# Branch-weight tiles of the gate phase addressed through the existing four-slot raw and low-part weight views

A Trainium2 kernel in raw Bass, reviewed for correctness before it was run.

## The reference

~~~python
import functools
import jax
import jax.numpy as jnp
from jax import lax
import numpy as np
D_MODEL = 1024
BATCH = 1
SEQ = 512
DEPTH = 1
DEC_BATCH = 8
DEC_SEQ = 8
PAST_LEN = 4096
PAGE_SIZE = 128
HEAD_DIM = 64
N_HEADS_A = 8
WIDTH_A = N_HEADS_A * HEAD_DIM
MOBA_BLOCK = 256
MOBA_TOPK = 3
Q_CHUNK = 128
N_HEADS_B = 8
WIDTH_B = N_HEADS_B * HEAD_DIM
D_DECAY_LORA = 64
D_AAA_LORA = 64
D_GATE_LORA = 128
RWKV_PROJ = 3 * WIDTH_B + D_DECAY_LORA + D_AAA_LORA + D_GATE_LORA
PROJ_W = 3 * WIDTH_A + RWKV_PROJ + 2 * D_MODEL
D_FF = 2816
CONV_W = 3
RMS_EPS = 1e-6
GN_EPS = 64e-5
SPLIT_IN = (WIDTH_A, 2 * WIDTH_A, 3 * WIDTH_A, 3 * WIDTH_A + RWKV_PROJ)
SPLIT_B = (WIDTH_B, 2 * WIDTH_B, 3 * WIDTH_B, 3 * WIDTH_B + D_DECAY_LORA, 3 * WIDTH_B + D_DECAY_LORA + D_AAA_LORA)
kernel_name = 'hybrid_moba_rwkv7_convffn_step'
def rmsnorm(x, g):
    xf = x.astype(jnp.float32)
    y = xf * lax.rsqrt(jnp.mean(xf * xf, axis=-1, keepdims=True) + RMS_EPS)
    return (y * g.astype(jnp.float32)).astype(x.dtype)
def moba_prompt(q, k, v):
    B, S, H, Dh = q.shape
    f32 = jnp.float32
    scale = Dh ** -0.5
    nb = -(-S // MOBA_BLOCK)
    pad = ((0, 0), (0, nb * MOBA_BLOCK - S), (0, 0), (0, 0))
    kb = jnp.pad(k, pad).reshape(B, nb, MOBA_BLOCK, H, Dh)
    vb = jnp.pad(v, pad).reshape(B, nb, MOBA_BLOCK, H, Dh)
    n_sel = min(MOBA_TOPK, nb - 1)
    n_chunk = S // Q_CHUNK
    hix = jnp.arange(H)[:, None, None]
    if n_sel > 0:
        kmean = jnp.mean(kb.astype(f32), axis=2)
        gate = jnp.einsum('bshd,bjhd->bhsj', q.astype(f32), kmean)
        past = jnp.arange(nb)[None, :] < (jnp.arange(S) // MOBA_BLOCK)[:, None]
        _, sel = lax.top_k(jnp.where(past, gate, -jnp.inf), n_sel)
    def chunk_fn(bc):
        b = bc // n_chunk
        q0 = (bc % n_chunk) * Q_CHUNK
        blk = q0 // MOBA_BLOCK
        qc = lax.dynamic_slice_in_dim(q[b], q0, Q_CHUNK, axis=0)
        k_own = kb[b, blk]
        v_own = vb[b, blk]
        qpos = q0 % MOBA_BLOCK + jnp.arange(Q_CHUNK)
        causal = jnp.arange(MOBA_BLOCK)[None, :] <= qpos[:, None]
        l_own = jnp.einsum('qhd,khd->hqk', qc, k_own).astype(f32) * scale
        l_own = jnp.where(causal[None], l_own, -jnp.inf)
        if n_sel == 0:
            p = jax.nn.softmax(l_own, axis=-1)
            o = jnp.einsum('hqk,khd->qhd', p, v_own.astype(f32))
        else:
            sel_c = lax.dynamic_slice_in_dim(sel[b], q0, Q_CHUNK, axis=1)
            k_g = kb[b][sel_c, :, hix]
            v_g = vb[b][sel_c, :, hix]
            l_sel = jnp.einsum('qhd,hqjkd->hqjk', qc, k_g).astype(f32) * scale
            valid = jnp.arange(n_sel) < blk
            l_sel = jnp.where(valid[None, None, :, None], l_sel, -jnp.inf)
            n_g = n_sel * MOBA_BLOCK
            p = jax.nn.softmax(jnp.concatenate([l_sel.reshape(H, Q_CHUNK, n_g), l_own], axis=-1), axis=-1)
            o = (jnp.einsum('hqjk,hqjkd->qhd', p[..., :n_g].reshape(H, Q_CHUNK, n_sel, MOBA_BLOCK), v_g.astype(f32))
                 + jnp.einsum('hqk,khd->qhd', p[..., n_g:], v_own.astype(f32)))
        return o.astype(q.dtype)
    out = lax.map(chunk_fn, jnp.arange(B * n_chunk))
    return out.reshape(B, S, H, Dh)
def moba_sample(q, k, v, cache_k, cache_v, page_table):
    DB, T, H, Dh = q.shape
    f32 = jnp.float32
    scale = Dh ** -0.5
    past_len = page_table.shape[1] * PAGE_SIZE
    ppb = MOBA_BLOCK // PAGE_SIZE
    c = past_len // MOBA_BLOCK
    n_sel = min(MOBA_TOPK, c)
    own_start = c * MOBA_BLOCK
    n_oc = past_len - own_start
    qf = q.astype(f32)
    parts = []
    if n_sel > 0:
        k_full = cache_k[page_table[:, :c * ppb]].astype(f32).reshape(DB, c, MOBA_BLOCK, H, Dh)
        kmean = jnp.mean(k_full, axis=2)
        gate = jnp.einsum('bthd,bjhd->bhtj', qf, kmean)
        _, sel = lax.top_k(gate, n_sel)
        logical = sel[..., None] * ppb + jnp.arange(ppb)
        phys = page_table[jnp.arange(DB)[:, None, None, None, None], logical]
        hix = jnp.arange(H)[None, :, None, None, None]
        k_g = cache_k[phys, :, hix].reshape(DB, H, T, n_sel * MOBA_BLOCK, Dh)
        v_g = cache_v[phys, :, hix].reshape(DB, H, T, n_sel * MOBA_BLOCK, Dh)
        parts.append((jnp.einsum('bthd,bhtkd->bhtk', qf, k_g.astype(f32)), v_g, 'bhtk,bhtkd->bthd'))
    if n_oc > 0:
        pages = page_table[:, own_start // PAGE_SIZE:]
        k_oc = cache_k[pages].reshape(DB, n_oc, H, Dh)
        v_oc = cache_v[pages].reshape(DB, n_oc, H, Dh)
        parts.append((jnp.einsum('bthd,bkhd->bhtk', qf, k_oc.astype(f32)), v_oc, 'bhtk,bkhd->bthd'))
    causal = jnp.tril(jnp.ones((T, T), dtype=bool))
    l_new = jnp.where(causal, jnp.einsum('bthd,bshd->bhts', qf, k.astype(f32)), -jnp.inf)
    parts.append((l_new, v, 'bhts,bshd->bthd'))
    probs = jax.nn.softmax(jnp.concatenate([lp for lp, _, _ in parts], axis=-1) * scale, axis=-1)
    cuts = [int(s) for s in np.cumsum([lp.shape[-1] for lp, _, _ in parts])[:-1]]
    out = jnp.zeros((DB, T, H, Dh), f32)
    for pr, (_, vals, spec) in zip(jnp.split(probs, cuts, axis=-1), parts):
        out = out + jnp.einsum(spec, pr, vals.astype(f32))
    return out.astype(q.dtype)
def rwkv7_branch(pb, prev_row, s0, mu, w0, w2, a0, a2, g2, k_k, k_a, r_k, lnx_g, lnx_b):
    B, T, _ = pb.shape
    f32 = jnp.float32
    H, N = N_HEADS_B, HEAD_DIM
    prev = jnp.concatenate([prev_row[:, None, :].astype(pb.dtype), pb[:, :-1]], axis=1)
    xm = pb + (prev - pb) * mu
    r, k, v, wd, ad, gd = jnp.split(xm, SPLIT_B, axis=-1)
    logw = -jax.nn.softplus(-(w0 + jnp.tanh(wd) @ w2).astype(f32)) - 0.5
    decay = jnp.exp(-jnp.exp(logw))
    a = jax.nn.sigmoid((a0 + ad @ a2).astype(f32))
    g = jax.nn.sigmoid(gd) @ g2
    hd = lambda t: t.astype(f32).reshape(B, T, H, N)
    r, k, v, decay, a = hd(r), hd(k), hd(v), hd(decay), hd(a)
    kk = k * k_k.astype(f32).reshape(H, N)
    kk = kk / jnp.maximum(jnp.linalg.norm(kk, axis=-1, keepdims=True), 1e-12)
    k = k * (1.0 + (a - 1.0) * k_a.astype(f32).reshape(H, N))
    def step(S, inp):
        r_t, w_t, k_t, v_t, a_t, b_t = inp
        sa = jnp.einsum('bhij,bhj->bhi', S, a_t)
        S = S * w_t[:, :, None, :] + sa[..., None] * b_t[:, :, None, :] + v_t[..., None] * k_t[:, :, None, :]
        return S, jnp.einsum('bhij,bhj->bhi', S, r_t)
    tm = lambda t: jnp.swapaxes(t, 0, 1)
    s_fin, y = lax.scan(step, s0.astype(f32), (tm(r), tm(decay), tm(k), tm(v), tm(-kk), tm(kk * a)))
    y = tm(y)
    mean = jnp.mean(y, axis=-1, keepdims=True)
    var = jnp.mean(jnp.square(y - mean), axis=-1, keepdims=True)
    yn = (y - mean) * lax.rsqrt(var + GN_EPS) * lnx_g.astype(f32).reshape(H, N) + lnx_b.astype(f32).reshape(H, N)
    bonus = jnp.sum(r * k * r_k.astype(f32), axis=-1, keepdims=True) * v
    out = (yn + bonus).reshape(B, T, WIDTH_B).astype(pb.dtype) * g
    return out, s_fin, pb[:, -1]
def trunk_layer(x, attend, shift_prev, wkv0, conv_prev, ln1_g, w_in, w_br_a, mu, w0, w2, a0, a2, g2,
                k_k, k_a, r_k, lnx_g, lnx_b, w_br_b, w_o, ln2_g, w_up, conv_w, conv_b, w_down):
    B, T, _ = x.shape
    xn = rmsnorm(x, ln1_g)
    qa, ka, va, pb, gates = jnp.split(xn @ w_in, SPLIT_IN, axis=-1)
    heads = lambda t: t.reshape(B, T, N_HEADS_A, HEAD_DIM)
    qa, ka, va = heads(qa), heads(ka), heads(va)
    y_a = attend(qa, ka, va).reshape(B, T, WIDTH_A) @ w_br_a
    y_b, wkv_new, shift_new = rwkv7_branch(pb, shift_prev, wkv0, mu, w0, w2, a0, a2, g2, k_k, k_a, r_k, lnx_g, lnx_b)
    y_b = y_b @ w_br_b
    g_a, g_b = jnp.split(jax.nn.sigmoid(gates), 2, axis=-1)
    h = x + (g_a * y_a + g_b * y_b) @ w_o
    u = rmsnorm(h, ln2_g) @ w_up
    uc = jnp.concatenate([conv_prev.astype(u.dtype), u], axis=1)
    cv = conv_b
    for i in range(CONV_W):
        cv = cv + uc[:, i:i + T] * conv_w[i]
    val, gt = jnp.split(cv, 2, axis=-1)
    out = h + (jax.nn.silu(gt) * val) @ w_down
    return out, (ka, va, wkv_new, shift_new, uc[:, -(CONV_W - 1):])
def setup_inputs(seed: int = 0) -> dict:
    key = jax.random.key(seed)
    ks = jax.random.split(key, 32)
    f32 = jnp.float32
    nrm = lambda k, shape, s: jax.random.normal(k, shape, f32) * s
    L = DEPTH
    n_pages = PAST_LEN // PAGE_SIZE
    n_used = DEC_BATCH * n_pages
    n_pool = n_used + max(1, n_used // 4)
    page_table = jax.random.permutation(ks[4], n_pool)[:n_used].reshape(DEC_BATCH, n_pages).astype(jnp.int32)
    return {
        'x_prompt': nrm(ks[0], (BATCH, SEQ, D_MODEL), 1.0),
        'x_sample': nrm(ks[1], (DEC_BATCH, DEC_SEQ, D_MODEL), 1.0),
        'cache_k': nrm(ks[2], (L, n_pool, PAGE_SIZE, N_HEADS_A, HEAD_DIM), 1.0),
        'cache_v': nrm(ks[3], (L, n_pool, PAGE_SIZE, N_HEADS_A, HEAD_DIM), 1.0),
        'page_table': page_table,
        'state_wkv': nrm(ks[5], (L, DEC_BATCH, N_HEADS_B, HEAD_DIM, HEAD_DIM), 0.3),
        'state_tshift': nrm(ks[6], (L, DEC_BATCH, RWKV_PROJ), 1.0),
        'state_conv': nrm(ks[7], (L, DEC_BATCH, CONV_W - 1, 2 * D_FF), 1.0),
        'ln1_g': 1.0 + nrm(ks[8], (L, D_MODEL), 0.02),
        'w_in': nrm(ks[9], (L, D_MODEL, PROJ_W), D_MODEL ** -0.5),
        'w_br_a': nrm(ks[10], (L, WIDTH_A, D_MODEL), WIDTH_A ** -0.5),
        'mu': jax.random.uniform(ks[11], (L, RWKV_PROJ), f32),
        'w0': jax.random.uniform(ks[12], (L, WIDTH_B), f32, -5.0, 1.0),
        'w2': nrm(ks[13], (L, D_DECAY_LORA, WIDTH_B), 0.1),
        'a0': nrm(ks[14], (L, WIDTH_B), 0.1),
        'a2': nrm(ks[15], (L, D_AAA_LORA, WIDTH_B), D_AAA_LORA ** -0.5),
        'g2': nrm(ks[16], (L, D_GATE_LORA, WIDTH_B), D_GATE_LORA ** -0.5),
        'k_k': 0.85 + nrm(ks[17], (L, WIDTH_B), 0.05),
        'k_a': 1.0 + nrm(ks[18], (L, WIDTH_B), 0.05),
        'r_k': nrm(ks[19], (L, N_HEADS_B, HEAD_DIM), 0.1),
        'lnx_g': 1.0 + nrm(ks[20], (L, WIDTH_B), 0.02),
        'lnx_b': nrm(ks[21], (L, WIDTH_B), 0.01),
        'w_br_b': nrm(ks[22], (L, WIDTH_B, D_MODEL), WIDTH_B ** -0.5),
        'w_o': nrm(ks[23], (L, D_MODEL, D_MODEL), D_MODEL ** -0.5),
        'ln2_g': 1.0 + nrm(ks[24], (L, D_MODEL), 0.02),
        'w_up': nrm(ks[25], (L, D_MODEL, 2 * D_FF), D_MODEL ** -0.5),
        'conv_w': nrm(ks[26], (L, CONV_W, 2 * D_FF), CONV_W ** -0.5),
        'conv_b': nrm(ks[27], (L, 2 * D_FF), 0.01),
        'w_down': nrm(ks[28], (L, D_FF, D_MODEL), D_FF ** -0.5),
        'lnf_g': 1.0 + nrm(ks[29], (D_MODEL,), 0.02),
    }
def reference(x_prompt, x_sample, cache_k, cache_v, page_table, state_wkv, state_tshift, state_conv,
              ln1_g, w_in, w_br_a, mu, w0, w2, a0, a2, g2, k_k, k_a, r_k, lnx_g, lnx_b, w_br_b, w_o,
              ln2_g, w_up, conv_w, conv_b, w_down, lnf_g):
    bp = x_prompt.shape[0]
    hp, hs = x_prompt, x_sample
    new_p, new_s = [], []
    for l in range(DEPTH):
        lw = (ln1_g[l], w_in[l], w_br_a[l], mu[l], w0[l], w2[l], a0[l], a2[l], g2[l], k_k[l], k_a[l],
              r_k[l], lnx_g[l], lnx_b[l], w_br_b[l], w_o[l], ln2_g[l], w_up[l], conv_w[l], conv_b[l], w_down[l])
        zero_shift = jnp.zeros((bp, RWKV_PROJ), x_prompt.dtype)
        zero_wkv = jnp.zeros((bp, N_HEADS_B, HEAD_DIM, HEAD_DIM), jnp.float32)
        zero_conv = jnp.zeros((bp, CONV_W - 1, 2 * D_FF), x_prompt.dtype)
        hp, st_p = trunk_layer(hp, moba_prompt, zero_shift, zero_wkv, zero_conv, *lw)
        attend_s = functools.partial(moba_sample, cache_k=cache_k[l], cache_v=cache_v[l], page_table=page_table)
        hs, st_s = trunk_layer(hs, attend_s, state_tshift[l], state_wkv[l], state_conv[l], *lw)
        new_p.append(st_p)
        new_s.append(st_s)
    y_prompt = rmsnorm(hp, lnf_g)
    y_sample = rmsnorm(hs, lnf_g)
    k_prompt, v_prompt, wkv_prompt, tshift_prompt, conv_prompt = [jnp.stack(z) for z in zip(*new_p)]
    k_sample, v_sample, wkv_sample, tshift_sample, conv_sample = [jnp.stack(z) for z in zip(*new_s)]
    return (y_prompt, y_sample, k_prompt, v_prompt, wkv_prompt, tshift_prompt, conv_prompt,
            k_sample, v_sample, wkv_sample, tshift_sample, conv_sample)
_drawn_inputs = setup_inputs
def setup_inputs(seed=0):
    import zlib
    import numpy as np
    out = dict(_drawn_inputs(seed))
    spreads = {}
    factors = {'lnx_g': 8.0,
     'lnx_b': 37.854,
     'ln2_g': 2.866,
     'conv_b': 7.903,
     'lnf_g': 8.538,
     'cache_k': 3.331,
     'cache_v': 3.204}
    for name, (base, spread) in spreads.items():
        noise = np.random.default_rng([zlib.crc32(name.encode()), seed]).standard_normal(out[name].shape)
        drawn = base * np.exp(spread * noise) if base else spread * noise
        out[name] = jnp.asarray(drawn.astype(out[name].dtype))
    for name, factor in factors.items():
        out[name] = (out[name] * factor).astype(out[name].dtype)
    return out
~~~

## The kernel before

This version read memory that it had not written, or went out of bounds:

~~~text
RuntimeError: Attempt to read data for sbuf tensor buffer16_at29440 (id: 39) accessed memory that's potentially conflicting with
  - buffer73_at29440 (line 225, 
~~~

Parts that the change does not touch are left out, as marked.

~~~python
from contextlib import ExitStack
import numpy as np
import concourse.bass as bass
from concourse import mybir
F32 = mybir.dt.float32
F32R = mybir.dt.float32r
I32 = mybir.dt.int32
ALU = mybir.AluOpType
ACT = mybir.ActivationFunctionType
AX = mybir.AxisListType
P = 128
D = 1024
KT = D // P
SEQ = 512
DB, DT = 8, 8
NS = DB * DT
T = SEQ + NS
HALF = T // 2
HD = 64
HP = 4
WA = 512
NPB = 1792 // P
NG = D // P
DFF = 2816
NF = DFF // P
PAST = 4096
PAGE = 128
NPG = PAST // PAGE
BLK = 256
NBLK = PAST // BLK
PAIRS = DB // 2
PER = NBLK + 1
STEPS = PAIRS * PER
FILLS = PAIRS * NBLK
RING = 3
OPS = 24
UNITS = 16
SAMPLE_POS = 7
CHUNK_STAGES = 17
SAMPLE_STAGES = 21
STAGES = CHUNK_STAGES * (SEQ // 64) + SAMPLE_STAGES
IN_ORDER = [8, 9, 10, 11, 24, 16, 17, 18, 19, 25, 12, 13, 14, 15, 20, 21, 22, 23] + list(range(8))
NV, NR, NQ = 4, 14, 8
TOPK = 3
C = 64
NCH = SEQ // C
SCALE = HD ** -0.5
NEG = -1e30
BIG = 1e30
EPS = 1e-6
GN_EPS = 64e-5
EM05 = float(np.exp(-0.5))
LEVELS = 6
SAMPLE_LEVELS = 3
ARENA = 52944
ALIGN = 8
W_GATE = 26
W_OUT = W_GATE + 3 * NG
W_UP = W_OUT + KT
W_DOWN = W_UP + 2 * NF
KH = NF // 2
PV = {}
# ... lines 63 to 67 left out
NPV = _at
CV = {}
# ... lines 70 to 75 left out
NCV = _at
# ... lines 77 to 188 left out
    return chunk_at, unit_at
CHUNK_AT, UNIT_AT = layout()
LAST_UNIT = max(i for i, part in UNIT_AT)
SAMPLE_END = max(i for (i, part), n in CHUNK_AT.items() if n < SAMPLE_POS * CHUNK_STAGES + SAMPLE_STAGES)
LAST_CHUNK = max(i for i, part in CHUNK_AT)
def fill_behind(i):
    return next(f for f in range(FILLS) if fill_step(f) - RING >= i)
EARLY_T = (NCH - 1) * C
LATE_T = T - EARLY_T
EARLY_AT = {(max(i for (i, part), n in CHUNK_AT.items() if n < SAMPLE_POS * CHUNK_STAGES) + 1 + k, 2): k for k in range(10)}
LATE_AT = {(LAST_CHUNK + 1 + k // 2, 2 * (k % 2)): k for k in range(7)}
STATES_IN, STATES_OUT, X_IN, GATES_IN = (fill_behind(i + 1) for i in (LAST_UNIT, SAMPLE_END, SAMPLE_END + 1, LAST_CHUNK))
GATE_AT = {(STEPS - 4, 2): (0, 0, 3), (STEPS - 3, 0): (0, 3, 4), (STEPS - 3, 2): (0, 4, 7), (STEPS - 2, 0): (0, 7, 8), (STEPS - 2, 2): (1, 0, 3),
           (STEPS - 1, 0): (1, 3, 4), (STEPS - 1, 2): (1, 4, 8)}
def gate_products(c, s):
    if s < 2:
        return 4 * c - 1 + s if c else 1 + s
    return 4 * c + (8 - s if c + 1 < NG else 6 - s)
def gate_tile(c, s):
    return 3 * c + s
def unit_of(u):
    return u // 4, u % 4
def build(nc, xin, kvcache, pages, s0t, sshift, sconv, pvec, consts, lora, w_in, w_br, w_o, w_up, w_down,
          yT, kT_out, v_out, vs_out, wkvp, tsh_out, conv_out, wkvs):
    ctx = ExitStack()
    with ctx:
        with nc.sbuf_tensor("below_ptab", [P, ARENA], F32), nc.sbuf_tensor("ptab", [1, DB * NPG], I32) as ptab:
            pass
        placed = [0]
        def view(at, *shape, dtype=F32):
            placed[0] += 1
            n = int(np.prod(shape))
            assert at + n <= ARENA and at % ALIGN == 0, (at, n)
            with ExitStack() as scope:
                if at:
                    scope.enter_context(nc.sbuf_tensor(f"before{placed[0]}", [P, at], F32))
                v = scope.enter_context(nc.sbuf_tensor(f"buffer{placed[0]}_at{at}", [P, n], dtype))[:, :]
            if len(shape) == 2:
                return v.rearrange("p (a b) -> p a b", a=shape[0])
            if len(shape) == 3:
                return v.rearrange("p (a b c) -> p a b c", a=shape[0], b=shape[1])
            return v
        def split_view(at, *shape):
            return view(at, *shape, dtype=F32R)
        xh, xl = split_view(37760, KT, T), split_view(4608, KT, T)
        xh1 = split_view(17920, KT, T)
        wh1 = [split_view(22528 + 1024 * i, KT, P) for i in range(2)]
        wl = [split_view(9216 + 1024 * i, KT, P) for i in range(4)]
        wh = [split_view(a, KT, P) for i, a in enumerate((42368, 43392, 10368))]
        wbh = [wh[2], split_view(36608, KT, P)]
        wbl = [split_view(a, KT, P) for a in (29440, 30464)]
        wrb = [view(a, KT, P) for a in (29440, 30464)]
        wvh = [view(25088 + 2048 * i, 2, KT, P, dtype=F32R) for i in range(2)]
        wvl = [view(9216 + 2048 * i, 2, KT, P, dtype=F32R) for i in range(2)]
        xlg = split_view(32000, KT, T)
        wlg = [split_view(27392 + 1024 * i, KT, P) for i in range(4)]
        oah, oal = split_view(4608, HP, T), split_view(13312, HP, T)
        ybh, ybl = split_view(6912, HP, T), split_view(15616, HP, T)
        mh, ml = split_view(22528, KT, T), split_view(17920, KT, T)
        wuh = [split_view(13312 + 1024 * i, KT, P) for i in range(2)]
        hhl = split_view(18176, NF, T)
        WD_AT = (15360, 9216, 10624, 12032)
        wdh = [split_view(a, KH, P) for a in (16768, 37760, 39168, 40576)]
        wdl = [split_view(a, KH, P) for a in WD_AT]
        ps = ctx.enter_context(nc.psum_tensor("ps", [P, 8, 512], F32))
        def sem(name):
            return ctx.enter_context(nc.semaphore(name))
        def sems(name, n):
            return [sem(f"{name}{i}") for i in range(n)]
        x = view(0, KT, T)
        x0 = view(32000, KT, T)
        xn = view(4608, KT, T)
        wr = [view(9216 + 1024 * i, KT, P) for i in range(4)]
        kvring = [view(a, 4, 2 * WA) for a in (17920, 4608, 8704)]
        oa = view(13312, HP, T)
        yb = view(15616, HP, T)
        ub = [view(13312 + 600 * i, 600) for i in range(2)]
        df = view(13312 + 1200, 600)
        qf, kf = view(13312, HP, T), view(0, HP, T)
        tmp = [view(37760 + T * i, T) for i in range(8)]
        knr = view(43392, T)
        dsq = view(34304, HP, T)
        wrg = [view(27392 + 1024 * i, KT, P) for i in range(4)]
        s0 = view(0, HP, DB, 64)
        ex = [view(2048 + 512 * i, DB, 64) for i in range(4)]
        vp = view(2304, 4, WA)
        vsm = view(42368, WA)
        rw = view(25088, 20, T)
        R, K, V, AL, BE = (rw[:, 4 * i:4 * i + 4, :] for i in range(5))
        wad = view(36608, T)
        gd = view(36608 + T, T)
        aa = view(37760, 2, HP, C)
        mm1 = view(38272, 2, HP, C)
        mkv = view(38784, 2, HP, C)
        bk = view(39296, 2, HP, C)
        tt = view(39808, 2, HP, C)
        amt = view(40320, LEVELS - 1, HP, C)
        xx = view(41600, HP, C)
        ww = view(41856, HP, C)
        uu = view(42112, HP, C)
        pr = view(42880, 2, SEQ)
        prT = [view(a, 4, P) for a in (12800, 43904)]
        BASE = 44784
# ... lines 292 to 332 left out
        EARLY = len(spare)
        hhh = [split_view(a, T) for a in spare + [4608 + T * i for i in range(NF - EARLY)]]
        sqa = [view(37760, T), view(15616, T), view(30848, T)]
        sqs = [[view(a, T) for a in b] for b in ((38336, 38912), (16192, 16768), (31456, 32064))]
        HALVES = [(0, 0), (1, 0), (0, 1), (1, 1)] + [(c, h) for c in range(2, KT) for h in range(2)]
# ... lines 338 to 394 left out
        kv_fill = sems("kv_fill", RING)
        w_a, w_g, w_u, w_d = sems("w_in", 4), sems("w_gate", 3), sems("w_up", 4), sems("w_down", 4)
        w_hi, w_lo, xh_ready, xs_even, xs_odd, hh_hi, hh_lo, yb_split, oa_split, st_stored = (sem(n) for n in (
            "w_hi", "w_lo", "xn_hi", "xn_lo_even", "xn_lo_odd", "hh_hi", "hh_lo", "yb_split", "oa_split", "state_stored"))
# ... lines 399 to 417 left out
        gn_mm, gn_dev, gn_sq, gn_rt, gn_nm, gn_aff, gn_out, yb_hi = (sem(n) for n in (
            "gn_mm", "gn_deviation", "gn_sq", "gn_rt", "gn_normed", "gn_affine", "gn_out", "yb_hi"))
        ga_mm, m_done, ga_sig, gn_rc = sem("gate_mm"), sem("m_done"), sem("gate_sigmoid"), sem("gn_inverse")
        ga_free = sems("gate_free", 4)
        o_mm, h_done = sem("o_mm"), sem("h_done")
# ... lines 423 to 427 left out
        N_STORES = 8
        block = ctx.enter_context(nc.Block())
        @block.sync
        def _(e):
# ... lines 432 to 450 left out
                w_tile(n)
            e.wait_ge(v_evac, 10)
            e.dma_start(v_out, vp[:, :, :]).then_inc(stored, 16)
            e.dma_start(vs_out, vsm[0:NS, :]).then_inc(stored, 16)
            for n in range(14, NV + NR + NQ):
                w_tile(n)
            e.wait_ge(tsh_done, NPB)
            e.dma_start(tsh_out, tsh[:, :, :]).then_inc(stored, 16)
            e.wait_ge(s_c1, 64)
            def fill(f):
                p, j = f // NBLK, f % NBLK
                found = [nc.values_load_multi_w_load_instructions(
                    ptab[0:1, (2 * p + s) * NPG + 2 * j:(2 * p + s) * NPG + 2 * j + 2], engines=(mybir.EngineType.SP,),
                    min_val=0, max_val=kvcache.shape[0] - 1)[1] for s in range(2)]
                if f >= RING:
                    e.wait_ge(sa_pv, fill_step(f - RING) + 1)
                elif f == 0:
                    e.wait_ge(p_tile, NR + NQ)
                for s in range(2):
                    for a, pg in enumerate(found[s]):
                        e.dma_start(kvring[slot_of(f)][:, 2 * s + a, :],
                                    kvcache[bass.ds(pg, 1)].rearrange("o p n -> p (o n)")).then_inc(kv_fill[slot_of(f)], 16)
            for f in range(FILLS):
                if f == STATES_IN:
                    e.wait_ge(at_oe, UNITS)
                    e.wait_ge(k_stored, 16)
                    e.wait_ge(stored, 48)
                    e.dma_start(s0[:, :, :, :].rearrange("p a b c -> p (a b c)"), s0t).then_inc(s_s0, 16)
                elif f == STATES_OUT:
                    e.wait_ge(ss_st, HP)
                    e.dma_start(wkvs, s0[:, :, :, :].rearrange("p a b c -> p (a b c)")).then_inc(ws_stored, 16)
                elif f == X_IN:
                    e.wait_ge(ws_stored, 16)
                    e.dma_start(x[:, :, :], xin).then_inc(s_x[0], 16)
                elif f == GATES_IN:
                    e.wait_ge(st_ready, NCH + 1)
                    e.dma_start(wkvp, st[:, :, :].rearrange("p a b -> p (a b)")).then_inc(st_stored, 16)
                    for s in range(2):
                        e.dma_start(wrg[s], w_in[26 + 8 * s]).then_inc(w_g[s], 16)
                    e.dma_start(wrg[2], w_br[0]).then_inc(w_g[2], 16)
                fill(f)
                if f == 2:
                    e.wait_ge(qk_out, 2 * HP)
                    e.dma_start(kT_out, kf[:, :, :]).then_inc(k_stored, 16)
            for c in range(1, NG):
                for s in range(2):
                    e.wait_ge(ga_mm, gate_products(c - 1, s))
                    e.dma_start(wrg[s], w_in[c + (26 + 8 * s)]).then_inc(w_g[s], 16)
                if c > 1:
                    e.wait_ge(ga_mm, gate_products(c - 2, 2))
                e.dma_start(wrb[c % 2], w_br[c]).then_inc(w_g[2], 16)
            for i in range(KT):
                if i < 4:
                    e.wait_ge(ga_mm, gate_products(*((NG - 1, 0), (NG - 1, 1), (NG - 2, 2), (NG - 1, 2))[i]))
                elif i >= 4:
                    e.wait_ge(o_mm, i - 3)
                e.dma_start(wrg[i % 4], w_o[i]).then_inc(w_a[i % 4], 16)
            def up_tiles(it):
                for s in range(4):
                    if it == 0:
                        e.wait_ge(o_mm, (1, 6, 6, 1)[s])
                    else:
                        e.wait_ge(up_mm, it * 4 + (s - 3))
                    e.dma_start(wr[s], tile_of(w_up, it * 2 + (s // 2 + NF * (s % 2)))).then_inc(w_u[s], 16)
            up_tiles(0)
            e.wait_ge(o_mm, KT)
            e.dma_start(scv[:, :, :], sconv).then_inc(s_s0, 16)
            for it in range(1, NF // 2):
                up_tiles(it)
            for i, (c, h) in enumerate(HALVES):
                if 1 <= i < 4:
                    e.wait_ge(up_mm, 2 * NF - 3 + i)
                elif i >= 4:
                    e.wait_ge(dn_mm, i - 3)
                e.dma_start(wd[i % 4], w_down[c][:, h * KH:(h + 1) * KH, :]).then_inc(w_d[i % 4], 16)
            e.wait_ge(up_cp, 2 * NF)
            e.dma_start(conv_out, cvo[:, :, :]).then_inc(stored, 16)
            for i in range(4):
                e.wait_ge(xn_ready, 2 * (i + 1))
                e.dma_start(yT[:, 2 * i:2 * i + 2, :], xn[:, 2 * i:2 * i + 2, :]).then_inc(stored, 16)
            e.wait_ge(k_stored, 16)
            e.wait_ge(ws_stored, 16)
            e.wait_ge(st_stored, 16)
            e.wait_ge(stored, 16 * N_STORES)
        @block.tensor
        def _(e):
            def split_product(outs, w, act, start, stop):
                wh_, wl_ = w
                for i, (lhs, rhs) in enumerate(((wh_, act[0]), (wh_, act[1]), (wl_, act[0]))):
                    for out, cols in outs:
                        ins = e.matmul(out, lhs, rhs[:, cols], start=(start and i == 0), stop=(stop and i == 2))
                return ins
            def halves_of(b):
                return [(ps[:, 2 * b + h, 0:HALF], slice(h * HALF, (h + 1) * HALF)) for h in range(2)]
            def padded_of(b):
                return [(ps[:, 2 * b, 0:256], slice(0, 256)), (ps[:, 2 * b + 1, 0:320], slice(256, T))]
            def project(outs, w, act, nk, done, k0=0, start=True, stop=True, a0=0, act_ready=None):
                for k in range(nk):
                    if act_ready is not None:
                        act_ready(a0 + k)
                    i = split_product(outs, (w[0][:, k0 + k, :], w[1][:, k0 + k, :]), (row_of(act[0], a0 + k), row_of(act[1], a0 + k)),
                                      start and k == 0, stop and k == nk - 1)
                i.then_inc(done, 1)
# ... lines 554 to 635 left out
            for m_ in range(NR + NQ):
# ... lines 637 to 641 left out
                else:
                    e.wait_ge(qk_out, m_ - NR - 1)
                project((padded_of if m_ < NR else halves_of)(m_ % 2), (wh1[m_ % 2], wl[m_ % 4]), xs1, KT, p_tile)
                if 2 <= m_ < 6:
                    lora_part(m_ - 2)
# ... lines 647 to 868 left out
            def chunk_stage(n):
# ... lines 870 to 878 left out
                else:
                    (chunk_w, chunk_u, chunk_y)[k - 14](c)
            def early_sums(hp, w, act):
                e.matmul(ps[:, 3 + hp % 2, 0:EARLY_T], w, act[:, 0:EARLY_T], start=True, stop=True).then_inc(gn_mm, 1)
            def early_norm(k):
                pair_ = range(2 * (k % 2), 2 * (k % 2) + 2)
# ... lines 885 to 932 left out
                        i = e.matmul(late(4)[:, hp, :], g2[:, hp * P:(hp + 1) * P], gd[:, EARLY_T:T], start=True, stop=True)
                    i.then_inc(gn_mm, 1)
            def end_work(i, part):
                if (i, part) in EARLY_AT:
                    early_norm(EARLY_AT[i, part])
                if (i, part) in LATE_AT:
                    late_norm(LATE_AT[i, part])
                if (i, part) in GATE_AT:
                    gate_part(0, *GATE_AT[i, part])
            def gate_part(c, s, k0, k1):
                if k0 == 0:
                    e.wait_ge(w_lo, W_GATE + gate_tile(c, s) + 1)
                    if c:
                        e.wait_ge(ga_free[s], c)
                    else:
                        e.wait_ge(gn_nm, HP + 1)
                for k in range(k0, k1):
                    if c == 0 and s == 0:
                        xn_split(1)(k)
                    i = split_product(halves_of(s), (wh[s][:, k, :], wlg[s][:, k, :]), (xh[:, k, :], xlg[:, k, :]), k == 0, k == KT - 1)
                if k1 == KT:
                    i.then_inc(ga_mm, 1)
            qk_step(0)
            for i in range(STEPS):
                if i:
                    turn_step(i)
                chunk_stage(CHUNK_AT.get((i, 0)))
                end_work(i, 0)
                attention(UNIT_AT.get((i, 1)))
                chunk_stage(CHUNK_AT.get((i, 1)))
                if i == 0:
                    turn_step(i)
                pv_step(i)
                if i + 1 < STEPS:
                    qk_step(i + 1)
                chunk_stage(CHUNK_AT.get((i, 2)))
                end_work(i, 2)
                if i > PER and i % PER == 11:
                    out_turn(i // PER - 1)
                attention(UNIT_AT.get((i, 3)))
                chunk_stage(CHUNK_AT.get((i, 3)))
            def branches(c):
                e.wait_ge(w_lo, W_GATE + gate_tile(c, 2) + 1)
                for s, act in ((3, (ybh, ybl)), (2, (oah, oal))):
                    if c:
                        e.wait_ge(ga_free[s], c)
                    else:
                        e.wait_ge((oa_split, yb_split)[s - 2], (2, HP)[s - 2])
                        if s == 3:
                            e.wait_ge(sa_oo, PAIRS + 1)
                    project(halves_of(s), (wbh[c % 2], wbl[c % 2]), act, HP, ga_mm, k0=HP * (s - 2))
            for c in range(NG):
                if c + 1 < NG:
                    gate_part(c + 1, 0, 0, KT)
                    if c == 0:
                        out_turn(PAIRS - 1)
                    gate_part(c + 1, 1, 0, KT)
                branches(c)
            for i in range(KT):
                e.wait_ge(w_lo, W_OUT + i + 1)
                if i == 0:
                    e.wait_ge(ga_free[0], NG)
                elif i < 3:
                    e.wait_ge(ga_free[i], NG)
                else:
                    e.wait_ge(h_done, i - 2)
                project(halves_of(i % 3), (wh[i % 3], wlg[i % 4]), (mh, ml), KT, o_mm,
                        act_ready=(lambda k: e.wait_ge(m_done, k + 1)) if i == 0 else None)
            for q in range(2 * NF):
                s = q % 4
                e.wait_ge(w_lo, W_UP + q + 1)
                if q < 3:
                    e.wait_ge(h_done, (7, 8, 6)[q])
                elif q == 3:
                    e.wait_ge(ms_ready, 2)
                else:
                    e.wait_ge(up_ev, q - 3)
                project(padded_of(s), (wuh[s % 2], wl[s]), xs, KT, up_mm, act_ready=xn_split(2) if q == 0 else None)
                if q == 0:
                    e.wait_ge(ga_free[3], NG)
                    square_sums(1)
            for i, (c, h) in enumerate(HALVES):
                e.wait_ge(w_lo, W_DOWN + i + 1)
                if h == 0:
                    if c < 3:
                        e.wait_ge(up_ev, 2 * NF - 3 + c)
                    else:
                        e.wait_ge(y_done, c - 2)
                project(halves_of(c % 3), (wdh[i % 4], wdl[i % 4]), (hhh, hhl), KH, dn_mm, start=(h == 0), stop=(h == 1),
                        a0=KH * h, act_ready=(lambda k: e.wait_ge(hh_lo, k + 1)) if c == 0 else None)
            e.wait_ge(up_ev, 2 * NF)
            square_sums(2)
        @block.scalar
        def _(e):
            def square_part(n, k):
                if k >= 3:
                    e.wait_ge(sq_sum, 6 * n + k - 2)
                e.activation(sqs[n][k % 2] if k else sqa[n], (x if n else x0)[:, k, :], ACT.Square).then_inc(sq_ready, 1)
            def root(n):
                e.wait_ge(ms_ready, n + 1)
                e.activation(rs, rs, ACT.Sqrt).then_inc(rt_ready, 1)
            def w_split(hi, raw, arrived, n):
                e.wait_ge(arrived, n)
                e.activation(hi[:, :, :], raw, ACT.Copy).then_inc(w_hi, 1)
            def w_next(n):
                hi = wvh[n // 2][:, n % 2] if n < NV else wh1[n % 2]
                w_split(hi, wr[n % 4], w_a[n % 4], 16 * (n // 4 + 1))
            e.wait_ge(own["attn"], 1)
            e.activation(rin[:, 0:1], ub[0][:, 0:1], ACT.Copy)
# ... lines 1042 to 1174 left out
            def end_work(i, part):
# ... lines 1176 to 1178 left out
                    late_norm(LATE_AT[i, part])
                if part == 2 and LAST_CHUNK < i <= LAST_CHUNK + KT // 2:
                    e.wait_ge(s_x[0], 32)
                    e.wait_ge(st_ready, NCH + 1)
                    for k in range(2 * (i - LAST_CHUNK) - 2, 2 * (i - LAST_CHUNK)):
                        e.activation(xh[:, k, :], x[:, k, :], ACT.Copy, scale=pcol("ln1", k)).then_inc(xh_ready, 1)
                if part == 2 and i in (STEPS - 5, STEPS - 4):
                    s = i - STEPS + 5
                    if s:
                        e.wait_ge(gn_mm, 3 * HP + 4)
                    w_split(wh[s], wrg[s], w_g[s], 16)
                if (i, part) == (STEPS - 3, 2):
                    e.wait_ge(sa_pv, STEPS - 2)
                    e.activation(oah[:, :, 0:SEQ], oa[:, :, 0:SEQ], ACT.Copy).then_inc(oa_hi, 1)
                if (i, part) == (STEPS - 2, 2):
                    e.wait_ge(sa_pv, STEPS - 1)
                    e.wait_ge(gn_out, HP + 1)
                    for hp in range(HP):
                        e.activation(ybh[:, hp, :], yb[:, hp, :], ACT.Copy).then_inc(yb_hi, 1)
                if (i, part) == (STEPS - 1, 0):
                    w_split(wh[2], wrg[2], w_g[2], 16)
            exp_step(0)
            for i in range(STEPS):
                pt_out(i)
                attention(UNIT_AT.get((i - 1, 3)))
                chunk_copies(CHUNK_AT.get((i, 0)))
                end_work(i, 0)
                chunk_copies(CHUNK_AT.get((i, 1)))
                attention(UNIT_AT.get((i, 1)))
                o_out(i)
                if i + 1 < STEPS:
                    exp_step(i + 1)
                chunk_copies(CHUNK_AT.get((i, 2)))
                end_work(i, 2)
                chunk_copies(CHUNK_AT.get((i, 3)))
                if i > PER and i % PER == 2:
                    weights(i // PER - 1)
            weights(PAIRS - 1)
            def gate_sigmoid(c, s):
                e.wait_ge(ga_free[s], c + 1)
                e.activation(gt[c % 2][s], gt[c % 2][s], ACT.Sigmoid).then_inc(ga_sig, 1)
            for c in range(NG):
                for s in range(2):
                    gate_sigmoid(c, s)
                    if c + 1 < NG:
                        w_split(wh[s], wrg[s], w_g[s], 16 * (c + 2))
                if c == 0:
                    e.wait_ge(sa_ot, PAIRS)
                    e.wait_ge(st_stored, 16)
                if c + 1 < NG:
                    w_split(wbh[(c + 1) % 2], wrb[(c + 1) % 2], w_g[2], 16 * (c + 2))
            def h_out(c):
                e.wait_ge(h_done, c + 1)
                e.activation(xh[:, c, :], x[:, c, :], ACT.Copy, scale=pcol("ln2", c)).then_inc(xh_ready, 1)
                square_part(1, c)
            for i in range(KT):
                if i < 3:
                    e.wait_ge(ga_mm, gate_products(*((NG - 1, 0), (NG - 1, 1), (NG - 2, 2))[i]))
                else:
                    e.wait_ge(o_mm, i - 2)
                w_split(wh[i % 3], wrg[i % 4], w_a[i % 4], 16 * (i // 4 + 1 + (7, 7, 6, 6)[i % 4]))
                if i >= 3:
                    h_out(i - 3)
            w_split(wuh[0], wr[0], w_u[0], 16)
            h_out(KT - 3)
            h_out(KT - 2)
            w_split(wuh[1], wr[1], w_u[1], 16)
            h_out(KT - 1)
            root(1)
            def hh_split(j):
                e.wait_ge(up_h, j + 1)
                e.activation(hhh[j], hh[:, j, :], ACT.Copy).then_inc(hh_hi, 1)
            for q in range(2 * NF):
                s, j = q % 4, q // 2
                col = j + NF * (q % 2)
                e.wait_ge(up_ev, q + 1)
                e.wait_ge(up_st, q + 1)
                if q >= 4:
                    e.wait_ge(up_h, j - 1)
                e.activation(cc[s], cu[s][:, 2:594], ACT.Identity, bias=pcol("cb", col), scale=pcol("cw2", col)).then_inc(up_c0, 1)
                n = q + 2
                if n < 2 * NF:
                    w_split(wuh[n % 2], wr[n % 4], w_u[n % 4], 16 * (n // 4 + 1))
                else:
                    w_split(wdh[n - 2 * NF], wd[n - 2 * NF], w_d[n - 2 * NF], 16)
                if q % 2:
                    e.wait_ge(up_cv, q + 1)
                    e.activation(cc[s], cc[s], ACT.Silu).then_inc(up_si, 1)
                elif 1 <= j <= EARLY:
                    hh_split(j - 1)
            for j in range(EARLY, NF):
                hh_split(j)
            for i in range(2, 2 * KT + 4):
                if i < 2 * KT:
                    w_split(wdh[i % 4], wd[i % 4], w_d[i % 4], 16 * (i // 4 + 1))
                if i >= 4 and HALVES[i - 4][1]:
                    c = HALVES[i - 4][0]
                    e.wait_ge(y_done, c + 1)
                    square_part(2, c)
            root(2)
        @block.gpsimd
        def _(e):
            def w_split(n, lo, raw, hi):
                e.wait_ge(w_hi, n + 1)
                e.tensor_tensor(lo[:, :, :], raw, hi[:, :, :], ALU.subtract).then_inc(w_lo, 1)
            def w_next(n):
                if n < NV:
                    w_split(n, wvl[n // 2][:, n % 2], wr[n % 4], wvh[n // 2][:, n % 2])
                else:
                    w_split(n, wl[n % 4], wr[n % 4], wh1[n % 2])
            def square_sum(n, k):
                e.wait_ge(sq_ready, n * KT + k + 1)
                if k > 1:
                    e.wait_ge(sq_sum, 6 * n + k - 1)
                e.tensor_tensor(sqa[n], sqa[n], sqs[n][k % 2], ALU.add).then_inc(sq_sum, 1)
            def last_rows(m_):
                e.wait_ge(u_ready, m_ + 1)
                e.tensor_copy(tsh[:, IN_ORDER[NV + m_] - 12, :], ub[m_ % 2][:, 512:593].rearrange("p (b n) -> p b n", n=9)[:, :, 0]).then_inc(tsh_done, 1)
            def decayed(hp):
                up_to = tmp[4 * (hp % 2) + 2]
                e.wait_ge(pr_b, hp + 1)
                e.wait_ge(pr_exp, 2 * hp + 2)
                e.tensor_copy(lc[:, hp, 0:8], up_to[:, 0:SEQ].rearrange("p (c n) -> p c n", n=C)[:, :, C - 1])
                e.tensor_copy(lc[:, hp, 8:16], up_to[:, SEQ:T].rearrange("p (c n) -> p c n", n=DT)[:, :, DT - 1])
                e.tensor_tensor(R[:, hp, :], R[:, hp, :], up_to, ALU.mult).then_inc(pr_r, 1)
            for n in range(6):
                w_next(n)
            for m_ in range(NR + NQ):
                if m_ < NR:
                    last_rows(m_)
                if m_ + 2 < NR + NQ:
                    w_next(NV + m_ + 2)
                if m_ in (15, 17, 19):
                    decayed((m_ - 15) // 2)
                elif m_ == 18:
                    e.wait_ge(qk_out, HP)
                    e.tensor_copy(qks[:, 0:HP, :], qf[:, :, SEQ:T]).then_inc(qks_done, 1)
            e.wait_ge(qk_out, 2 * HP)
            e.tensor_copy(qks[:, HP:2 * HP, :], kf[:, :, SEQ:T]).then_inc(qks_done, 1)
            decayed(HP - 1)
            def stage(n):
                e.wait_ge(ch_ev, n * 5 + 1)
                if n:
                    e.wait_ge(ch_x, products(chunk_of(n)))
                for l in range(LEVELS - 1):
                    i = e.tensor_tensor(amt[:, l, :, :], aa[:, 1, :, :], mone("lvl", 128 + 64 * l), ALU.mult)
                i.then_inc(ch_amt, 1)
            for n in range(NCH + 1):
                stage(n)
            for n in range(3 * NG):
                c, s = n // 3, n % 3
                if s < 2:
                    w_split(W_GATE + n, wlg[s], wrg[s], wh[s])
                else:
                    w_split(W_GATE + n, wbl[c % 2], wrb[c % 2], wbh[c % 2])
            for i in range(KT):
                w_split(W_OUT + i, wlg[i % 4], wrg[i % 4], wh[i % 3])
                if i >= 4:
                    square_sum(1, i - 3)
            w_split(W_UP, wl[0], wr[0], wuh[0])
            square_sum(1, KT - 3)
            square_sum(1, KT - 2)
            w_split(W_UP + 1, wl[1], wr[1], wuh[1])
            e.wait_ge(o_mm, KT)
            for s in range(4):
                i = e.memset(cu[s][:, 0:2], 0.0)
            i.then_inc(up_z, 1)
            e.wait_ge(s_s0, 32)
            for q in range(2 * NF):
                s, j = q % 4, q // 2
                col = j + NF * (q % 2)
                if q >= 4:
                    e.wait_ge(up_cv, q - 3)
                e.tensor_copy(cu[s][:, 514:594].rearrange("p (b n) -> p b n", b=DB)[:, :, 0:2],
                              scv[:, col, :].rearrange("p (b n) -> p b n", b=DB)).then_inc(up_st, 1)
                e.wait_ge(up_ev, q + 1)
                e.tensor_copy(cvo[:, col, :].rearrange("p (b n) -> p b n", b=9),
                              cu[s][:, 512:602].rearrange("p (b n) -> p b n", b=9)[:, :, 0:2]).then_inc(up_cp, 1)
                n = q + 2
                if n < 2 * NF:
                    w_split(W_UP + n, wl[n % 4], wr[n % 4], wuh[n % 2])
                else:
                    w_split(W_UP + n, wdl[n - 2 * NF], wd[n - 2 * NF], wdh[n - 2 * NF])
            for i in range(2, 2 * KT + 4):
                if i < 2 * KT:
                    w_split(W_DOWN + i, wdl[i % 4], wd[i % 4], wdh[i % 4])
                if i >= 4 and HALVES[i - 4][1] and 1 <= HALVES[i - 4][0] < KT - 1:
                    square_sum(2, HALVES[i - 4][0])
        @block.vector
        def _(e):
            def rstd(n):
                own_ = Line(e, own["norm"], 2 * n)
                e.wait_ge(sq_used, n + 1)
                own_.did(e.tensor_scalar(lin(rs), pair(3), 1.0 / D, EPS, ALU.mult, ALU.add))
                own_.settle()
                e.sem_inc(ms_ready, 1)
                e.wait_ge(rt_ready, n + 1)
                own_.did(e.reciprocal(rs, rs))
                own_.settle()
            def normed(gain, n=None):
                for k in range(KT + 2):
                    if k < KT:
                        e.scalar_tensor_tensor(out=xn[:, k, :], in0=x[:, k, :], scalar=pcol(gain, k), in1=rs,
                                               op0=ALU.mult, op1=ALU.mult).then_inc(xn_ready, 1)
                    if n is not None and k >= 2 and k % 2 == 0:
# ... lines 1384 to 1419 left out
            SH = 2
# ... lines 1421 to 1790 left out
            def gate_out(c, s):
                e.wait_ge(ga_mm, gate_products(c, s))
                e.tensor_tensor(lin(gt[c % 2][s]), pair(s), lin(rs), ALU.mult).then_inc(ga_free[s], 1)
            low_step(0)
# ... lines 1795 to 1832 left out
            for c in range(NG):
# ... lines 1834 to 1837 left out
                for s, g in ((3, g1), (2, g0)):
                    e.wait_ge(ga_sig, 2 * c + s - 1)
                    e.wait_ge(ga_mm, gate_products(c, s))
                    e.tensor_tensor(lin(g), lin(g), pair(s), ALU.mult).then_inc(ga_free[s], 1)
                e.wait_ge(ga_free[2], c + 1)
# ... lines 1843 to 1906 left out
_ARGS = ["xin", "kvcache", "pages", "s0t", "sshift", "sconv", "pvec", "consts", "lora", "w_in", "w_br", "w_o", "w_up", "w_down"]
_OUTS = [("yT", (P, KT, T)), ("kT", (P, HP, T)), ("v", (P, 4, WA)), ("vs", (NS, WA)), ("wkvp", (P, HP * HD)),
         ("tsh", (P, NPB, 9)), ("conv", (P, 2 * NF, 18)), ("wkvs", (P, HP * DB * HD))]
def kernel(**inputs):
# ... lines 1911 to 1921 left out
    d = {
# ... lines 1923 to 1933 left out
        "w_in": tiles(a["w_in"][0], KT),
        "w_br": np.concatenate([tiles(a["w_br_a"][0], HP), tiles(a["w_br_b"][0], HP)], axis=2),
        "w_o": tiles(a["w_o"][0], KT),
        "w_up": tiles(a["w_up"][0], KT),
# ... lines 1938 to 1941 left out
    for name in _ARGS:
        v = np.ascontiguousarray(d[name])
        arrays["in_" + name] = v
        args.append(nc.dram_tensor("in_" + name, v.shape, mybir.dt.from_np(v.dtype), kind="ExternalInput").ap())
    for name, shape in _OUTS:
        args.append(nc.dram_tensor("out_" + name, shape, F32, kind="ExternalOutput").ap())
# ... lines 1948 to 1964 left out
~~~

## The change

The gate phase streams three weight tiles per output column: two gate tiles and one branch tile, the latter double-buffered. The change drops the separate views `wrb` and `wbl` and uses slots 2 and 3 of `wrg` and `wlg`, which cover the same SBUF addresses. The DMA, the high split on ScalarE, the low split on GpSimd and the matmul then name each slot by one pair of views, as the tiles of `w_o` already do.

~~~diff
--- before.py
+++ after.py
@@ -235,10 +235,8 @@
         wh1 = [split_view(22528 + 1024 * i, KT, P) for i in range(2)]
         wl = [split_view(9216 + 1024 * i, KT, P) for i in range(4)]
         wh = [split_view(a, KT, P) for i, a in enumerate((42368, 43392, 10368))]
         wbh = [wh[2], split_view(36608, KT, P)]
-        wbl = [split_view(a, KT, P) for a in (29440, 30464)]
-        wrb = [view(a, KT, P) for a in (29440, 30464)]
         wvh = [view(25088 + 2048 * i, 2, KT, P, dtype=F32R) for i in range(2)]
         wvl = [view(9216 + 2048 * i, 2, KT, P, dtype=F32R) for i in range(2)]
         xlg = split_view(32000, KT, T)
         wlg = [split_view(27392 + 1024 * i, KT, P) for i in range(4)]
@@ -497,9 +495,9 @@
                     e.wait_ge(ga_mm, gate_products(c - 1, s))
                     e.dma_start(wrg[s], w_in[c + (26 + 8 * s)]).then_inc(w_g[s], 16)
                 if c > 1:
                     e.wait_ge(ga_mm, gate_products(c - 2, 2))
-                e.dma_start(wrb[c % 2], w_br[c]).then_inc(w_g[2], 16)
+                e.dma_start(wrg[2 + c % 2], w_br[c]).then_inc(w_g[2], 16)
             for i in range(KT):
                 if i < 4:
                     e.wait_ge(ga_mm, gate_products(*((NG - 1, 0), (NG - 1, 1), (NG - 2, 2), (NG - 1, 2))[i]))
                 elif i >= 4:
@@ -979,9 +977,9 @@
                     else:
                         e.wait_ge((oa_split, yb_split)[s - 2], (2, HP)[s - 2])
                         if s == 3:
                             e.wait_ge(sa_oo, PAIRS + 1)
-                    project(halves_of(s), (wbh[c % 2], wbl[c % 2]), act, HP, ga_mm, k0=HP * (s - 2))
+                    project(halves_of(s), (wbh[c % 2], wlg[2 + c % 2]), act, HP, ga_mm, k0=HP * (s - 2))
             for c in range(NG):
                 if c + 1 < NG:
                     gate_part(c + 1, 0, 0, KT)
                     if c == 0:
@@ -1225,9 +1223,9 @@
                 if c == 0:
                     e.wait_ge(sa_ot, PAIRS)
                     e.wait_ge(st_stored, 16)
                 if c + 1 < NG:
-                    w_split(wbh[(c + 1) % 2], wrb[(c + 1) % 2], w_g[2], 16 * (c + 2))
+                    w_split(wbh[(c + 1) % 2], wrg[2 + (c + 1) % 2], w_g[2], 16 * (c + 2))
             def h_out(c):
                 e.wait_ge(h_done, c + 1)
                 e.activation(xh[:, c, :], x[:, c, :], ACT.Copy, scale=pcol("ln2", c)).then_inc(xh_ready, 1)
                 square_part(1, c)
@@ -1329,9 +1327,9 @@
                 c, s = n // 3, n % 3
                 if s < 2:
                     w_split(W_GATE + n, wlg[s], wrg[s], wh[s])
                 else:
-                    w_split(W_GATE + n, wbl[c % 2], wrb[c % 2], wbh[c % 2])
+                    w_split(W_GATE + n, wlg[2 + c % 2], wrg[2 + c % 2], wbh[c % 2])
             for i in range(KT):
                 w_split(W_OUT + i, wlg[i % 4], wrg[i % 4], wh[i % 3])
                 if i >= 4:
                     square_sum(1, i - 3)
~~~

## The check

The check is the build for the chip, then a run in the instruction-level simulator with its race detector on. The run must end, and the outputs must be finite and agree with the reference within bounds. The ways it can end:

A. it passes
B. a data race: two accesses to the same memory (SBUF, PSUM or DRAM) that nothing orders, a PSUM bank conflict among them
C. a semaphore race: a wait that different increments can meet, or an increment or clear that is not ordered with a wait and can change what the wait sees
D. deadlock or hang: instructions wait on each other for ever, whether the build finds the cycle, the simulator stops, or the run times out
E. NaN or inf turns up in an output or on the way
F. wrong values: finite, but they differ from the reference by more than the check allows
G. a read of memory that was never written or still holds another tile's data, or an access out of bounds
H. the build refuses the kernel: no space, an operand or instruction that the hardware rules do not allow, or a check of the builder such as low-precision accumulation
I. the chip stops the program with an error

## The review, before the run

**Addresses and handles.** `wrg` and `wlg` start at 27392 with a step of 1024, so slots 2 and 3 are 29440 and 30464. These are the addresses of the removed `wrb` and `wbl`.

Counting `view()` calls makes buffer16 the old `wrb[0]` and buffer73 `wrg[2]`. Tile 0 was loaded by `e.dma_start(wrg[2], w_br[0])`, while GpSimd read it through `wrb[0]`. Now the DMA, ScalarE and GpSimd all use `wrg[2 + c % 2]`. The low part is written and read through `wlg[2 + c % 2]`. The reported read is closed.

**In-place split.** `lo` overwrites `raw` only after `e.wait_ge(w_hi, n + 1)`, so ScalarE has finished reading `raw`. The F32R/F32 overlay is the pattern `wlg[s]`, `wrg[s]` already use. Safe.

**`ga_mm` counts.** Gate tiles of c=0 give 1 and 2. Each trip then adds gate(c+1,0), gate(c+1,1) (the last trip neither of these), branch s=3, branch s=2. `gate_products(0,2)` is 6, `(6,2)` is 30 and `(7,2)` is 32, all matching the PE order.

**Slot reuse.** Branch DMA c≥2 waits for branches(c-2), the last reader of its slot. `w_o` tiles 0 to 3 wait for 27, 28, 30 and 32, the last readers of slots 0 to 3. `wh[2]` is rewritten after 30, which is right because c=7 uses `wbh[1]`. Safe.

**`w_hi`/`w_lo`.** ScalarE and GpSimd both go (c,0), (c,1), (c,2). The bases 26, 50, 58 and 102 agree with the tile counts. `w_a` restarts from (7,7,6,6), which is right for 26 earlier tiles.

**Deadlock.** From c=2 on, SP waits for 4c-5, 4c-4 and 4c-2, which increase. Each product needs only splits that ScalarE issues earlier. No cycle is visible.

**Slot 3 at c=1.** This DMA covers part of `V` with no branch wait. It follows `ga_mm >= 2`, hence `gn_nm`, and `wrg[2]` already overlays other `V` rows after `st_ready`. Probably safe, though some readers are not shown.

**Least trusted: `w_g[2]`.** Two slots, `wrg[2]` and `wrg[3]`, share one completion semaphore. Every other weight ring shown has one semaphore per slot.

Branch DMA c is issued once `ga_mm >= 4c-2`. That proves branches(c-2) are done, and so that ScalarE passed its wait for tile c-2. It does not prove that ScalarE passed the wait for tile c-1, `w_g[2] >= 16c`. That wait stands after `w_split(wh[1], ...)` in trip c-2, and nothing PE needs to reach 4c-2 follows it.

With c=2: SP sees `ga_mm >= 6`. PE needed `w_lo` for (1,0), (1,1) and (0,2), not (1,2). ScalarE may still be before its wait for 32, and SP never learned that DMA 1 landed. DMA 2 then adds to the same semaphore, so increments of DMA 1 and DMA 2 can jointly meet 32.

c=1 looks the same. DMA 1 follows `ga_mm >= 2`, produced in PE's last step. ScalarE's wait for 16 sits at `(STEPS - 1, 0)`, and no visible dependency puts it first.

The Trainium skill's DMA page says that two DMAs in flight on one semaphore can satisfy the earlier wait before the earlier data has landed. It also says that one issuing engine gives no completion order. In practice a product takes long enough that DMA c-1 has probably landed, so values would likely be right. A detector that works by ordering rather than timing should still object.

The contrast supports this. `w_g[0]` and `w_g[1]` are reissued only after the product that consumed the preceding tile. `w_u`, `w_d`, `w_a` and `kv_fill` also cycle per slot. The preceding version stopped at GpSimd's read of tile 0, before branch DMA 1 could issue, so its run never exercised this overlap.

**Numerics and build.** Arithmetic, shapes and `k0=HP * (s - 2)` are unchanged. The views have identical shapes and dtypes.

Chances: A 0.29, B 0.08, C 0.48, D 0.04, E 0.01, F 0.03, G 0.05, H 0.01, I 0.01.

Forecast: C

## The result

The version failed with a semaphore race.

~~~text
SemaphoreRace: SP (I-3915) increments semaphore 117:w_gate2 from 32 to 48 and is not ordered after Activation (I-16518)'s wait for it >= 32, which can be met by SP (I-3909) (incremented it to 32) and also by this update: on hardware the wait may pass after either.
~~~

## The repair

A later version passed the same check. Against the failing version:

~~~diff
--- before.py
+++ after.py
@@ -490,19 +490,19 @@
                 if f == 2:
                     e.wait_ge(qk_out, 2 * HP)
                     e.dma_start(kT_out, kf[:, :, :]).then_inc(k_stored, 16)
             for c in range(1, NG):
                 for s in range(2):
                     e.wait_ge(ga_mm, gate_products(c - 1, s))
                     e.dma_start(wrg[s], w_in[c + (26 + 8 * s)]).then_inc(w_g[s], 16)
                 if c > 1:
                     e.wait_ge(ga_mm, gate_products(c - 2, 2))
-                e.dma_start(wrg[2 + c % 2], w_br[c]).then_inc(w_g[2], 16)
+                e.dma_start(wrg[2 + c % 2], w_br[c]).then_inc(w_a[3] if c % 2 else w_g[2], 16)
             for i in range(KT):
                 if i < 4:
                     e.wait_ge(ga_mm, gate_products(*((NG - 1, 0), (NG - 1, 1), (NG - 2, 2), (NG - 1, 2))[i]))
                 elif i >= 4:
                     e.wait_ge(o_mm, i - 3)
                 e.dma_start(wrg[i % 4], w_o[i]).then_inc(w_a[i % 4], 16)
             def up_tiles(it):
                 for s in range(4):
                     if it == 0:
@@ -1218,29 +1218,32 @@
             for c in range(NG):
                 for s in range(2):
                     gate_sigmoid(c, s)
                     if c + 1 < NG:
                         w_split(wh[s], wrg[s], w_g[s], 16 * (c + 2))
                 if c == 0:
                     e.wait_ge(sa_ot, PAIRS)
                     e.wait_ge(st_stored, 16)
                 if c + 1 < NG:
-                    w_split(wbh[(c + 1) % 2], wrg[2 + (c + 1) % 2], w_g[2], 16 * (c + 2))
+                    if c % 2:
+                        w_split(wbh[0], wrg[2], w_g[2], 8 * (c + 3))
+                    else:
+                        w_split(wbh[1], wrg[3], w_a[3], 8 * (c + 14))
             def h_out(c):
                 e.wait_ge(h_done, c + 1)
                 e.activation(xh[:, c, :], x[:, c, :], ACT.Copy, scale=pcol("ln2", c)).then_inc(xh_ready, 1)
                 square_part(1, c)
             for i in range(KT):
                 if i < 3:
                     e.wait_ge(ga_mm, gate_products(*((NG - 1, 0), (NG - 1, 1), (NG - 2, 2))[i]))
                 else:
                     e.wait_ge(o_mm, i - 2)
-                w_split(wh[i % 3], wrg[i % 4], w_a[i % 4], 16 * (i // 4 + 1 + (7, 7, 6, 6)[i % 4]))
+                w_split(wh[i % 3], wrg[i % 4], w_a[i % 4], 16 * (i // 4 + 1 + (7, 7, 6, 10)[i % 4]))
                 if i >= 3:
                     h_out(i - 3)
             w_split(wuh[0], wr[0], w_u[0], 16)
             h_out(KT - 3)
             h_out(KT - 2)
             w_split(wuh[1], wr[1], w_u[1], 16)
             h_out(KT - 1)
             root(1)
             def hh_split(j):
~~~

## Which parts matter

Each of these was run through the same check:

- only the part of the repair at lines 499 to 499 (from `e.dma_start(wrg[2 + c % 2], w_br[c]).then_inc(w_g[2], 16)`) of the failing version: deadlocked ("DeadlockException: Deadlock detected! / simulate(): machine quiescent with 31 timeline(s) still parked — deadlock: /   core 0 I-10910: parked on SemWait { wait: SyncWait { sync_type: semaphore, id: 127, ant_name: Some("w_lo"), wait_mode: sem_ge_imm, wait_value: Some(36), wait_reg: None }, receive_overhead_ns: 12 }")
- only the part of the repair at lines 1227 to 1227 (from `w_split(wbh[(c + 1) % 2], wrg[2 + (c + 1) % 2], w_g[2], 16 * (c + 2))`) of the failing version: deadlocked ("DeadlockException: Deadlock detected! / simulate(): machine quiescent with 31 timeline(s) still parked — deadlock: /   core 0 I-10759: parked on SemWait { wait: SyncWait { sync_type: semaphore, id: 127, ant_name: Some("w_lo"), wait_mode: sem_ge_imm, wait_value: Some(33), wait_reg: None }, receive_overhead_ns: 12 }")
- only the part of the repair at lines 1237 to 1237 (from `w_split(wh[i % 3], wrg[i % 4], w_a[i % 4], 16 * (i // 4 + 1 + (7, 7, 6`) of the failing version: failed with a semaphore race, as before
- the repair without its part at lines 499 to 499 (from `e.dma_start(wrg[2 + c % 2], w_br[c]).then_inc(w_g[2], 16)`) of the failing version: deadlocked ("DeadlockException: Deadlock detected! / simulate(): machine quiescent with 31 timeline(s) still parked — deadlock: /   core 0 I-10759: parked on SemWait { wait: SyncWait { sync_type: semaphore, id: 127, ant_name: Some("w_lo"), wait_mode: sem_ge_imm, wait_value: Some(33), wait_reg: None }, receive_overhead_ns: 12 }")
- the repair without its part at lines 1227 to 1227 (from `w_split(wbh[(c + 1) % 2], wrg[2 + (c + 1) % 2], w_g[2], 16 * (c + 2))`) of the failing version: deadlocked ("DeadlockException: Deadlock detected! / simulate(): machine quiescent with 31 timeline(s) still parked — deadlock: /   core 0 I-10910: parked on SemWait { wait: SyncWait { sync_type: semaphore, id: 127, ant_name: Some("w_lo"), wait_mode: sem_ge_imm, wait_value: Some(36), wait_reg: None }, receive_overhead_ns: 12 }")
- the repair without its part at lines 1237 to 1237 (from `w_split(wh[i % 3], wrg[i % 4], w_a[i % 4], 16 * (i // 4 + 1 + (7, 7, 6`) of the failing version: failed with a data race ("RaceCondition: Single-core race (core 0) / READ(buffer70_at30464) without proper synchronization with prior op WRITE(buffer70_at30464) that updates w_in3 to 176, but this READ only waited on w_in3 >= 160. The prior op is SDMA packets on HWDGE queue of SP (qSPDynamicHW) engines 0,1,2,3,4,5,6,7,8,9,10,11,12,13,14,15 (#327 on engine 0). / Prior Instruction I-3953 :  SP DMACopy wait:S[gate_mm]>=32 out=[dt.float32@buffer70_at30464_set:[[1024, 128], [1, 1024]]] in=[dt.float32@in_w_o_set+393216:[[1024, 128], [1, 1024]]] queue=qSPDynamicHW mode=Copy oob_is_err=T")

## Why

The fault is one completion semaphore for two slots. `e.dma_start(wrg[2 + c % 2], w_br[c]).then_inc(w_g[2], 16)` alternates between `wrg[2]` and `wrg[3]`, but every tile raises `w_g[2]`. ScalarE waits for tile c+1 with `16 * (c + 2)`. The semaphore was already shared in the earlier version. The change removed the handle conflict that had stopped that version first, and kept the sharing.

**The message.** Tile 0 brings `w_gate2` to 16, tile 1 to 32 and tile 2 to 48. I-3909 is the tile 1 DMA and I-3915 the tile 2 DMA: the SP loop body at c=2 is three waits and three DMAs, six instructions. The wait for 32 is ScalarE's, in trip c=0, for tile 1.

SP issues tile 2 after `ga_mm >= gate_products(0, 2)`, which is 6. To reach 6, PE needs `w_lo` of at most 31, the count after gate tile (1,1). Tile 1 of the branch weights is (1,2) and needs 32. ScalarE splits (1,1) before it reaches its wait for (1,2), so 6 can arrive while that wait is still ahead. Nothing tells SP that the wait has passed. The increment to 48 is therefore not ordered after it.

**The repair.** Even tiles keep `w_g[2]` and odd tiles use `w_a[3]`, one semaphore per slot. Tile c now shares its semaphore with tile c-2. The existing wait for `gate_products(c - 2, 2)` proves `branches(c-2)` done, hence `w_lo` and `w_hi` of that tile, hence ScalarE's wait passed. This is a cure: the missing order is now proved by a wait that was already there.

All three lines are needed, as the runs show.

- **Line 499 alone, or the repair without 1227.** `w_g[2]` now rises only for even tiles. ScalarE's trip c=0 wait for 32 is met by tile 2. Its trip c=1 wait for 48, for tile (2,2), needs tile 4. SP reaches that DMA only after its c=4 wait for `ga_mm` 11. PE would produce 11 in `gate_part(3, 0)`, which starts by waiting for `w_lo` 36. GpSimd cannot pass 34 until ScalarE splits (2,2). That is the parked 36.
- **Line 1227 alone, or the repair without 499.** ScalarE's trip c=0 waits for `w_a[3] >= 112`. Six of the first 26 tiles left it at 96, and the next increment is `w_o` tile 3, after SP's c loop. SP stops at c=3 on `ga_mm` 7. PE would produce 7 in `gate_part(2, 0)`, which waits for `w_lo` 33, while ScalarE holds back (1,2). That is the parked 33.
- **Line 1237 alone** leaves the semaphore race. It is bookkeeping: odd tiles 1, 3, 5 and 7 add four increments, so the base goes from 6 to 10.
- **Without 1237**, `w_o` tile 3 is awaited at 112 although `w_a[3]` stands at 160 and the tile brings 176. The data race on `buffer70_at30464`, which is `wrg[3]`, quotes exactly 176 against 160.

The renaming to `wrg` and `wlg` and the addresses have nothing to do with the race. They stay as they are, and so do the `ga_mm` waits, which are enough once each slot has its own semaphore.

**Not settled.** The message names only the pair of tiles 1 and 2. Whether tile 1's increment was also unordered with ScalarE's wait for 16 is not shown; the repair puts those two on different semaphores anyway. Giving odd tiles a fresh semaphore instead of `w_a[3]`, which would leave line 1237 alone, is not run.

## On a chip

It could do harm: the Trainium skill's DMA page says a DMA's engines add to the semaphore one by one, and that a second DMA in flight on the same semaphore can satisfy the first one's wait early, with stale partitions observed on trn2 in one test program. Here ScalarE could then split a partly landed `wrg[3]` and give wrong branch sums. It would need tile 1 still in flight after PE reached `ga_mm` 6, so it is probably rare; no chip run is shown.

## The review in hindsight

The review forecast the right letter and the right pair. The deciding step was to ask what SP knows when it issues tile 2: "PE needed `w_lo` for (1,0), (1,1) and (0,2), not (1,2)." It then concluded that "increments of DMA 1 and DMA 2 can jointly meet 32", which is the wait and the pair that the tool named. The comparison with weight rings that have a semaphore per slot pointed straight at the repair.

One supporting sentence is weaker than stated: the earlier version stopped "before branch DMA 1 could issue". DMA 1 needs `ga_mm >= 2`, which needs `w_lo` 28, while GpSimd's read of tile 0 is the step to 29. On the lines printed, that read therefore need not come before DMA 1, as the review's own remark on c=1 implies. DMA 2 does come after it, because `branches(0)` waits for 29, and that is enough for the conclusion.

Its claim that c=1 "looks the same" was not confirmed by the message.

## What to carry to other kernels

When a load alternates between slots, count semaphores against slots: a reuse wait that proves tile c-2 consumed does not by itself show that the wait for tile c-1 on a shared semaphore has passed. For each DMA, ask whether its issue condition implies that the consumer has passed every earlier wait on that semaphore. When moving increments to an existing semaphore, change producer, consumer and every later threshold together: here each partial change failed, by deadlock, by the old semaphore race or by a data race. When a change clears an early stop, recheck the synchronisation behind it that no run had yet reached.
